# A change to a kernel

A Trainium2 kernel in Tile. Each change is traced through the code before it is run; then its result is given, and at the end why.

## The inputs

From the reference program:

~~~python
D_MODEL = 1024
BATCH = 1
SEQ = 256
DEPTH = 1
N_META = 16
CONV_CH = 512
CONV_KERNEL = 31
RWKV_WIDTH = 512
RWKV_HEAD = 64
RWKV_HEADS = RWKV_WIDTH // RWKV_HEAD
RANK_W = 64
RANK_A = 64
RANK_G = 128
N_BRANCH = 2
SHIFT_TOTAL = 3 * RWKV_WIDTH + RANK_W + RANK_A + RANK_G
IN_SPLITS = [CONV_CH, 2 * CONV_CH, 2 * CONV_CH + SHIFT_TOTAL]
IN_TOTAL = 2 * CONV_CH + SHIFT_TOTAL + N_BRANCH * D_MODEL
RWKV_SPLITS = [RWKV_WIDTH, 2 * RWKV_WIDTH, 3 * RWKV_WIDTH, 3 * RWKV_WIDTH + RANK_W, 3 * RWKV_WIDTH + RANK_W + RANK_A]
PEER_HEADS = 8
PEER_NKEYS = 128
PEER_EXPERTS = PEER_NKEYS * PEER_NKEYS
PEER_DHALF = 128
PEER_TOPK = 16
TOK_BLOCK = 256
RMS_EPS = 1e-6
LN_EPS = 1e-5
GN_EPS = 64e-5
DEPTH_2 = 2
N_MEM = 256
GLA_HEADS = 6
GLA_DK = 64
GLA_DV = 128
GLA_K = GLA_HEADS * GLA_DK
GLA_V = GLA_HEADS * GLA_DV
GLA_GATE_RANK = 16
GLA_TAU = 16.0
GLA_CHUNK = 64
SB_HEADS = 12
SB_DIM = 64
SB_W = SB_HEADS * SB_DIM
SB_BLOCK = 128
MEM_HEADS = 4
MEM_DIM = 64
PEER_KEYS = 128
def setup_inputs(seed=0):
    out = dict(first_inputs(seed))
    for name, value in second_inputs(seed + 1).items():
        if name != "x":
            out[name + "_2"] = value
    return out
def setup_inputs(seed=0):
    import zlib
    import numpy as np
    out = dict(_drawn_inputs(seed))
    spreads = {}
    factors = {'g_mix': 2.885,
     'conv_b': 2.915,
     'conv_ln_g': 3.823,
     'conv_ln_b': 3.883,
     'w_up': 6.371,
     'k_k': 3.321,
     'k_a': 2.985,
     'gn_g': 4.021,
     'gn_b': 4.138,
     'g_final': 4.083,
     'mem_2': 3.422,
     'a_b_gate_2': 4.829,
     'a_head_g_2': 4.441,
     'a_w_mem_kv_2': 3.774,
     'b_w_mem_kv_2': 4.361}
    for name, (base, spread) in spreads.items():
        noise = np.random.default_rng([zlib.crc32(name.encode()), seed]).standard_normal(out[name].shape)
        drawn = base * np.exp(spread * noise) if base else spread * noise
        out[name] = __import__('jax').numpy.asarray(drawn.astype(out[name].dtype))
    for name, factor in factors.items():
        out[name] = (out[name] * factor).astype(out[name].dtype)
    return out
~~~

## The kernel

This version passes the check below. Parts that the changes do not touch are left out, as marked.

~~~python
from contextlib import ExitStack, nullcontext
import concourse.bass as bass
import concourse.tile as tile
from concourse import mybir
F32 = mybir.dt.float32
F32R = mybir.dt.float32r
U32 = mybir.dt.uint32
I32 = mybir.dt.int32
AF = mybir.ActivationFunctionType
OP = mybir.AluOpType
AX = mybir.AxisListType
PSUM = bass.MemoryType.PSUM
TAIL = 3
PACE = 1
RAW, PARTS = 4, 3
FMIN = -3.4028234663852886e38
RMS_EPS, LN_EPS, GN_EPS = 1e-6, 1e-5, 64e-5
def offsets(spec):
    o, n = {}, 0
    for name, w in spec:
        o[name] = slice(n, n + w)
        n += w
    return o, n
VEC1 = [("g_mix", 8), ("g_ffn", 8), ("conv_b", 4), ("conv_ln_g", 4), ("conv_ln_b", 4), ("mu", 14), ("w0", 4),
        ("a0", 4), ("k_k", 4), ("k_a", 4), ("r_k", 4), ("gn_g", 4), ("gn_b", 4), ("conv_w", 124)]
# ... lines 26 to 29 left out
class Net:
    def __init__(self, ctx, nc, tc):
        self.nc, self.tc = nc, tc
        self.cst = ctx.enter_context(tc.tile_pool(name="cst", bufs=1))
        self.sp = ctx.enter_context(tc.tile_pool(name="sp", bufs=PARTS))
        self.xp = ctx.enter_context(tc.tile_pool(name="xp", bufs=1))
        self.ps = ctx.enter_context(tc.tile_pool(name="ps", bufs=2, space=PSUM))
        iota_i = self.sp.tile([128, 128], I32, tag="raw", name="iota_i", bufs=RAW)
# ... lines 38 to 40 left out
        col_i = self.sp.tile([128, 1], I32, tag="raw", name="col_i", bufs=RAW)
        nc.gpsimd.iota(col_i, pattern=[[0, 1]], base=0, channel_multiplier=1)
        self.col = self.cst.tile([128, 1], F32, name="col")
        nc.vector.tensor_copy(self.col, col_i)
        self.ident = self.cst.tile([128, 128], F32, name="ident")
        self.ready = nc.vector.tensor_scalar(self.ident, self.iota, self.col, None, op0=OP.is_equal)
        self.vec2 = self.mark = None
        self.los = []
# ... lines 49 to 55 left out
            self.eps[e] = t
        warm = self.cst.tile([128, 1], F32, name="warm")
        nc.scalar.activation(warm, self.eps[RMS_EPS], AF.Sqrt)
    def stream(self, ap, n=1024):
        nc = self.nc
        raw = self.sp.tile([128, n], F32, tag="raw", name="raw", bufs=RAW)
        nc.sync.dma_start(raw, ap)
        self.chore(self.share)
        hi = self.sp.tile([128, n], F32R, tag="hi", name="hi")
# ... lines 65 to 71 stand in the diff
        while self.due >= 1 and self.chores:
            self.chores.pop(0)()
            self.due -= 1
        self.due = min(self.due, 1.0)
    def clear(self, G):
        assert not self.chores
        v = G.rearrange("(p n) o -> p (n o)", p=128).rearrange("p (i r n) -> p i r n", r=2, n=256)
        z = self.zero[:, None, :].to_broadcast([128, 2, 256])
        for i in range(32):
            self.chores.append(lambda d=v[:, i]: self.nc.sync.dma_start(d, z))
    def behind(self):
        return self.tc.issue_after(self.mark.ins) if self.mark is not None else nullcontext()
    def split(self, hi, lo, src):
        nc = self.nc
        nc.scalar.copy(hi, src)
        nc.vector.tensor_tensor(lo, src, hi.bitcast(F32), op=OP.subtract)
    def mm3(self, out, lh, ll, rh, rl, start, stop):
        mm = self.nc.tensor.matmul
        mm(out, lh, rh, start=start, stop=False)
        mm(out, lh, rl, start=False, stop=False)
        mm(out, ll, rh, start=False, stop=stop)
    def mm8(self, out, hi, lo, xh, xl):
        for i, (l, r) in enumerate(((hi, xh), (hi, xl), (lo, xh))):
# ... lines 95 to 97 left out
    def proj_T(self, wblk, xh, xl, n):
        hi, lo = self.stream(wblk)
        pa = self.ps.tile([128, 512], F32, tag="a", name="pz", bufs=4)
        if self.mark is not None:
            self.mm8(pa[:, :n], hi, lo, xh, xl)
            return pa[:, :n]
        for c in range(8):
            s = slice(c * 128, c * 128 + 128)
            self.mm3(pa[:, :n], hi[:, s], lo[:, s], xh[:, c], xl[:, c], c == 0, c == 7)
        return pa[:, :n]
    def proj_T4(self, wblk, xh, xl):
        hi, lo = self.stream(wblk)
        pa = self.ps.tile([128, 2, 256], F32, tag="a", name="pz4", bufs=4)
        for j in range(2):
            for c in range(4):
                s = slice((j * 4 + c) * 128, (j * 4 + c) * 128 + 128)
                self.mm3(pa[:, j], hi[:, s], lo[:, s], xh[:, c], xl[:, c], c == 0, c == 3)
        return pa
    def proj_nat(self, wrows, xh, xl, order=None):
        order = order or range(wrows.shape[0])
        po = [self.ps.tile([128, 512], F32, tag="y", name="po", bufs=4) for i in range(4)]
        self.acc_nat(po, order, lambda c: (xh[:, c], xl[:, c], *self.stream(wrows[c])))
        return po
    def acc_nat(self, po, order, get):
        mm = self.nc.tensor.matmul
        order = list(order)
        nk = len(order)
        def step(k, q, xh, xl, hi, lo):
            ts = slice((q // 2) * 128, (q // 2) * 128 + 128)
            h = slice((q % 2) * 512, (q % 2) * 512 + 512)
            f, l = k == 0, k == nk - 1
            mm(po[q], xh[:, ts], hi[:, h], start=f, stop=False)
            mm(po[q], xh[:, ts], lo[:, h], start=False, stop=False)
            mm(po[q], xl[:, ts], hi[:, h], start=False, stop=l)
# ... lines 132 to 152 left out
    def to_xT(self, nat, xh, xl, col, diag=None, gvec=None, pool=None, n=128, halves=(0, 1), tag="a", defer=None):
        nc = self.nc
        for half in halves:
            pt = self.ps.tile([128, 4, 128], F32, tag=tag, name="ptr", bufs=4)
            for c in range(4):
                cc = half * 4 + c
                x = nat[:, cc * 128:cc * 128 + 128]
                if diag is None:
                    nc.tensor.transpose(pt[:, c, :n], x, self.ident[:n, :n])
                else:
                    nc.tensor.matmul(pt[:, c, :n], x, diag, start=True, stop=True)
            h = slice(half * 4, half * 4 + 4)
            src = pt[:, :, :n]
            if gvec is not None:
                xf = pool.tile([128, 4, 128], F32, tag="xf", name="xf", bufs=6)
                self.mark = nc.vector.tensor_tensor(xf[:, :, :n], src, gvec[:, h, None].to_broadcast([128, 4, n]),
                                                    op=OP.mult)
                src = xf[:, :, :n]
            hi, lo = xh[:, h, col:col + n], xl[:, h, col:col + n]
            if defer is None:
                self.split(hi, lo, src)
            else:
                nc.scalar.copy(hi, src)
                defer.append(lambda lo=lo, hi=hi, src=src: nc.vector.tensor_tensor(lo, src, hi.bitcast(F32),
                                                                                   op=OP.subtract))
    def bmask(self, pool, tp):
        nc, V = self.nc, self.nc.vector
# ... lines 180 to 183 left out
        V.tensor_scalar(pi, pi, 63, None, op0=OP.bitwise_and)
        x = tp.tile([128, 64], I32, name="xorm")
        V.tensor_tensor(x, ci, pi.to_broadcast([128, 64]), op=OP.bitwise_xor)
# ... lines 187 to 192 left out
        V.tensor_scalar(cm, self.col, 64.0, -64.0, op0=OP.is_ge, op1=OP.mult)
        V.tensor_tensor(cm, cm, self.col, op=OP.add)
        m = {}
        for name, op in (("gt", OP.is_gt), ("ge", OP.is_ge), ("lt", OP.is_lt), ("eq", OP.is_equal)):
            m[name] = pool.tile([128, 64], F32, name="m" + name)
            V.tensor_scalar(m[name], self.iota[:, :64], cm, None, op0=op)
        def new(name, k, val, other):
            m[name] = pool.tile([128, 64], F32, name=name)
            V.scalar_tensor_tensor(m[name], xf[:, k], float(val), other, op0=OP.is_equal, op1=OP.mult)
        for k in range(1, 6):
            new(f"lo{k}", k, 1, m["lt"])
        new("up0", 0, 1, m["gt"])
        m["h64"] = pool.tile([128, 128], F32, name="h64")
        hc = tp.tile([128, 128], F32, name="hc")
        V.tensor_scalar(hc, self.iota, 64.0, None, op0=OP.is_ge)
        V.tensor_scalar(cm, self.col, 64.0, None, op0=OP.is_ge)
        V.tensor_scalar(m["h64"], hc, cm, None, op0=OP.is_equal)
        return m
    def block1(self, a, xh_out, xl_out, stop=None):
        nc, tc = self.nc, self.tc
        V, S, PE = nc.vector, nc.scalar, nc.tensor
        NE = 0.60653065971263342
        with ExitStack() as ctx:
            mp = ctx.enter_context(tc.tile_pool(name="mp", bufs=1))
            vec = mp.tile([128, NV1], F32, name="vec")
# ... lines 218 to 225 stand in the diff
                    n = 16 if tt == 0 else 128
                    xi = st.tile([128, 1024], F32, tag="xi", name="xi", bufs=3)
                    nc.sync.dma_start(xi[:n], a["meta"] if tt == 0 else a["x"][tt * 128 - 128:tt * 128])
                    xs_.append((tt, n, xi))
                    if tt == 1:
                        nc.sync.dma_start(vec, a["vec1"])
                late = []
                for tt, n, xi in xs_:
                    with tc.issue_after(self.ready.ins):
# ... lines 235 to 240 left out
            cd = ctx.enter_context(tc.tile_pool(name="cd", bufs=1))
# ... lines 242 to 244 left out
            V.tensor_scalar(omu, vc("mu"), -1.0, 1.0, op0=OP.mult, op1=OP.add)
            zf = f1.tile([128, 14, 272], F32, name="zf")
            for n, i in enumerate((4, 5, 6, 7, 12, 13, 0, 1, 2, 3, 8, 9, 10, 11)):
# ... lines 248 to 252 left out
                S.copy(z[:, 1:], pz)
                S.activation(zf[:, i], pz, AF.Copy, scale=omu[:, i:i + 1])
                V.scalar_tensor_tensor(zf[:, i], z[:, 0:272], vc("mu", i), zf[:, i], op0=OP.mult, op1=OP.add)
            r_, k_, v_ = zf[:, 0:4], zf[:, 4:8], zf[:, 8:12]
            self.clear(a["G"][0])
            self.share = 2
            with tc.issue_after(self.los[5].ins):
# ... lines 260 to 262 left out
            on = mp.tile([128, 128], F32, name="on")
            nc.gpsimd.memset(on, 1.0 / 512)
            cu = cd.tile([128, 4, 302], F32, name="cu")
            nc.gpsimd.memset(cu[:, :, 0:30], 0.0)
            acc = mp.tile([128, 4, 256], F32, name="acc")
            def gate_proj(i):
                t = mp.tile([128, 256], F32, tag="gt", name="gt", bufs=2)
                S.copy(t, self.proj_T(a["w_in"][22 + i], xh[:, :, 16:], xl[:, :, 16:], 256))
                nc.gpsimd.dma_start(gates[:, i], t)
            def cw(j, i):
                return vec[:, VO1["conv_w"].start + j * 4 + i:VO1["conv_w"].start + j * 4 + i + 1]
            gates = self.dr.tile([128, 16, 256], F32, name="gates")
            def filler():
                for i in range(4):
                    pz = self.proj_T(a["w_in"][4 + i], xh, xl, 272)
                    S.activation(cu[:, i, 30:], pz, AF.Sigmoid)
                    yield
                    pz = self.proj_T(a["w_in"][i], xh, xl, 272)
                    V.tensor_tensor(cu[:, i, 30:], cu[:, i, 30:], pz, op=OP.mult)
                    yield
                for i in range(4):
                    for j in range(31):
                        V.scalar_tensor_tensor(acc[:, i], cu[:, i, 16 + j:272 + j], cw(j, i),
                                               acc[:, i] if j else vc("conv_b", i).to_broadcast([128, 256]),
# ... lines 287 to 328 left out
            hs = mp.tile([128, 4, 8], F32, name="hs")
# ... lines 330 to 334 left out
            pt = self.ps.tile([128, 4, 128], F32, tag="y", name="pt8", bufs=4)
# ... lines 336 to 384 left out
            H = (slice(0, 64), slice(64, 128))
# ... lines 386 to 436 left out
            def yp(nm):
                return self.ps.tile([128, 4, 64], F32, tag="y", name="yp" + nm, bufs=4)
            def prepare(ci):
                nm = f"c{ci}"
                rw = lambda tag, bufs=5: ch.tile([128, 4, 64], F32, tag=tag, name=tag + nm, bufs=bufs)
                D = {}
# ... lines 443 to 447 left out
                    V.tensor_tensor(D[out], pl, bc4(m["gt"]), op=OP.mult)
# ... lines 449 to 454 left out
                A = D["A"]
                W = rw("W")
                V.tensor_tensor(W, A, bc4(m["up0"]), op=OP.mult)
                V.tensor_tensor(W, bc4(m["eq"]), W, op=OP.subtract)
# ... lines 459 to 461 left out
                    tiles(pm, (W, m["eq"]))
# ... lines 463 to 475 left out
                for x in ("bb", "kb", "vv"):
                    pt = yp(nm)
                    tiles(pt, (o[x], m["eq"]))
# ... lines 479 to 482 left out
            def sequence(first, last, st):
                for ci in range(first, last):
                    D = pre[ci]
# ... lines 486 to 498 left out
                    if ci != 4:
                        pt = yp(nm)
# ... lines 501 to 585 left out
    def rows(self, pool, src, tag):
        t = pool.tile([128, 1024], F32, tag=tag, name="row" + tag)
        self.nc.gpsimd.dma_start(t, src.partition_broadcast(128))
        return t
    def load_res(self, pool, h):
        s = []
        for tt in range(2):
# ... lines 593 to 596 left out
    def add_rms(self, pool, s, po, grow, xh, xl, norm=False):
        V = self.nc.vector
        late = []
        for tt in range(2):
            t = s[tt]
            H = [slice(i * 512, i * 512 + 512) for i in range(2)]
            for i in range(2):
                V.tensor_tensor(t[:, H[i]], t[:, H[i]], po[2 * tt + i], op=OP.add)
            r, dg = self.rms_diag(pool, [t[:, h] for h in H], 128)
            tg = pool.tile([128, 1024], F32, tag="tgr", name="tgr", bufs=2)
            for h in H:
                self.mark = V.tensor_tensor(tg[:, h], t[:, h], grow[:, h], op=OP.mult)
            if xh is not None:
                self.to_xT(tg, xh, xl, tt * 128, dg, tag="ay"[tt], defer=late)
            if norm:
                late.append(lambda t=t, tg=tg, r=r: self.nc.gpsimd.tensor_scalar(t, tg, r, None, op0=OP.mult))
        with self.behind():
            for f in late:
                f()
    def add_ln(self, pool, s, po, a, which, xh=None, xl=None, dst=None):
        nc, V = self.nc, self.nc.vector
        l, j = which
        grow = self.rows(pool, a["ln_rows"][(l * 2 + j) * 2], "g")
        brow = self.rows(pool, a["ln_rows"][(l * 2 + j) * 2 + 1], "b")
        H = [slice(i * 512, i * 512 + 512) for i in range(2)]
        late = []
        for tt in range(2):
            t = s[tt]
            st = pool.tile([128, 2, 6], F32, tag="lnst", name="lnst", bufs=2)
            mv = pool.tile([128, 4], F32, tag="lnmv", name="lnmv", bufs=2)
            for i, c in enumerate(H):
                V.scalar_tensor_tensor(t[:, c], t[:, c], ALPHA, po[2 * tt + i], op0=OP.mult, op1=OP.add)
                V.bn_stats(st[:, i], t[:, c])
            V.bn_aggr(mv[:, 0:2], st)
            nc.scalar.activation(mv[:, 2:3], mv[:, 1:2], AF.Sqrt, bias=self.eps[LN_EPS])
            for c in H:
                V.scalar_tensor_tensor(t[:, c], t[:, c], mv[:, 0:1], grow[:, c], op0=OP.subtract, op1=OP.mult)
            V.reciprocal(mv[:, 3:4], mv[:, 2:3])
            for i, c in enumerate(H):
                self.mark = V.scalar_tensor_tensor(t[:, c], t[:, c], mv[:, 3:4], brow[:, c], op0=OP.mult, op1=OP.add)
                if xh is not None:
                    self.to_xT(t, xh, xl, tt * 128, halves=(i,), tag="ay"[tt], defer=late)
                else:
                    nc.sync.dma_start(dst[tt * 128:tt * 128 + 128, c], t[:, c])
            if xh is not None and dst is not None:
                nc.gpsimd.dma_start(dst[tt * 128:tt * 128 + 128], t)
        with self.behind():
            for f in late:
                f()
    def mem_kv(self, mp, a, wk, wv):
        nc, S = self.nc, self.nc.scalar
        mh, ml = (mp.tile([128, 8, 256], F32R, name="mem" + x) for x in "hl")
        for i in range(2):
            raw = self.sp.tile([128, 4, 256], F32, tag="raw", name="memr", bufs=RAW)
# ... lines 651 to 657 left out
        for c4 in range(2):
            hi, lo = self.stream(wv[c4])
# ... lines 660 to 668 left out
    def mem_attention(self, mp, kT, vm, qmT, fh, fl_):
        nc, V, S, PE = self.nc, self.nc.vector, self.nc.scalar, self.nc.tensor
        mT = mp.tile([128, 2, 256], F32, name="moT")
        pT = {(pr, h): mp.tile([128, 2, 256], F32, name=f"mpT{pr}{h}") for pr in range(2) for h in range(2)}
        def finish(pr, h, tt, e):
            ts = slice(tt * 128, tt * 128 + 128)
            pt = self.ps.tile([128, 2, 128], F32, tag="a", name="pmt", bufs=4)
# ... lines 676 to 679 left out
        for pr in range(2):
            for h in range(2):
                H = slice(h * 64, h * 64 + 64)
# ... lines 683 to 699 left out
        for pr in range(2):
            po = self.ps.tile([128, 512], F32, tag="a", name="pmo", bufs=4)
            for h in range(2):
                H = slice(h * 64, h * 64 + 64)
# ... lines 704 to 709 left out
    def proj_v(self, wrows, xh, xl, out, fill):
        po = [self.ps.tile([128, 512], F32, tag="y", name="po", bufs=4) for i in range(4)]
        for c in range(8):
            hi, lo = self.stream(wrows[c], 768)
# ... lines 714 to 722 left out
        for tt in range(2):
            self.nc.scalar.copy(out[:, tt, :512], po[2 * tt])
            self.nc.scalar.copy(out[:, tt, 512:], po[2 * tt + 1][:, :256])
    def mixer_a(self, a, first, xh, xl, xh_out, xl_out, dst):
        nc, tc = self.nc, self.tc
        V, S, PE = nc.vector, nc.scalar, nc.tensor
        v2 = self.vec2
        with tc.tile_pool(name="fa", bufs=1) as fp, tc.tile_pool(name="mm", bufs=1) as mm, \
                tc.tile_pool(name="ma", bufs=1) as mp:
# ... lines 732 to 736 left out
            hi, lo = self.stream(a["a_w_glr"], 128)
# ... lines 738 to 796 left out
            for hd in range(6):
                p, H = hd // 2, slice((hd % 2) * 64, (hd % 2) * 64 + 64)
                pa = self.ps.tile([128, 2, 128], F32, tag="y", name="pat", bufs=4)
# ... lines 800 to 804 left out
            for tt in range(2):
                pt = self.ps.tile([128, 3, 128], F32, tag="y", name="pkt", bufs=4)
# ... lines 807 to 810 left out
            for n in range(3):
                T = slice((n % 2) * 64, (n % 2) * 64 + 64)
                pd = self.ps.tile([128, 3, 128], F32, tag="y", name="pdu", bufs=4)
                for p in range(3):
                    for h in range(2):
                        H = slice(h * 64, h * 64 + 64)
# ... lines 817 to 826 left out
            for hd in range(6):
                p, H = hd // 2, slice((hd % 2) * 64, (hd % 2) * 64 + 64)
# ... lines 829 to 839 left out
            hs, hsT = self.head_select(mp)
# ... lines 841 to 861 left out
    def head_select(self, mp):
        nc = self.nc
        hs = mp.tile([128, 8, 8], F32, name="hs")
# ... lines 865 to 869 left out
    def mixer_b(self, a, first, xh, xl, xh_out, xl_out, dst):
        nc, tc = self.nc, self.tc
        V, S, PE = nc.vector, nc.scalar, nc.tensor
        with tc.tile_pool(name="fb", bufs=1) as fp, tc.tile_pool(name="mm", bufs=1) as mm, \
                tc.tile_pool(name="mb", bufs=1) as mp:
# ... lines 875 to 880 left out
            for i in range(2):
                S.copy(qm[:, i], self.proj_T(W[6 + i], xh, xl, 256))
            gen = self.mem_attention(mm, *kv, qm, fh, fl_)
            fill = lambda: next(gen, None)
# ... lines 885 to 888 left out
            V.tensor_scalar(tri, self.iota, self.col, None, op0=OP.is_le)
            one = mp.tile([128, 128], F32, name="one")
            nc.gpsimd.memset(one, 1.0)
            mk3 = mp.tile([128, 3, 128], F32, name="mk3")
            for i in range(2):
                V.tensor_scalar(mk3[:, i], self.iota, self.col, None, op0=OP.is_gt)
# ... lines 895 to 899 left out
            def softplus(g):
                G = slice(6 * g, 6 * g + 6)
                S.activation(sp[:, G], zz[:, G], AF.Abs)
                S.activation(sp[:, G], sp[:, G], AF.Exp, scale=-1.0)
                S.activation(sp[:, G], sp[:, G], AF.Ln, bias=1.0)
                V.scalar_tensor_tensor(sp[:, G], zz[:, G], 0.0, sp[:, G], op0=OP.max, op1=OP.add)
                for hd in range(6 * g, 6 * g + 6):
                    V.tensor_tensor(d2(sp[:, hd, 0:256]), d2(sp[:, hd, 0:256]), mk3[:, 0:2], op=OP.mult)
            for p in range(6):
                S.activation(q[:, p], self.proj_T(W[p], xh, xl, 256), AF.Copy, scale=0.125)
                fill()
                S.copy(k[:, p], self.proj_T(W[8 + p], xh, xl, 256))
                fill()
                for j in range(2):
                    hd, H = 2 * p + j, slice(j * 64, j * 64 + 64)
                    pz = self.ps.tile([128, 512], F32, tag="y", name="psz", bufs=4)
                    PE.matmul(pz[:, 0:128], k[H, p, 0:128], q[H, p, 0:128], start=True, stop=True)
                    PE.matmul(pz[:, 128:256], k[H, p, 128:256], q[H, p, 128:256], start=True, stop=True)
                    PE.matmul(pz[:, 256:384], k[H, p, 0:128], q[H, p, 128:256], start=True, stop=True)
                    S.copy(zz[:, hd], pz[:, :384])
# ... lines 920 to 922 left out
            for p in range(6):
                po = self.ps.tile([128, 512], F32, tag="y", name="pso", bufs=4)
                for j in range(2):
                    hd, H = 2 * p + j, slice(j * 64, j * 64 + 64)
                    pr = self.ps.tile([128, 512], F32, tag="a", name="psr", bufs=4)
# ... lines 928 to 931 left out
                    V.tensor_tensor(z, z, pr[:, :384], op=OP.subtract)
                    S.activation(z, z, AF.Exp)
                    V.scalar_tensor_tensor(d2(z), d2(z), 1.0, mk3, op0=OP.min, op1=OP.mult)
                    vs = slice(hd * 64, hd * 64 + 64)
                    PE.matmul(po[H, 0:128], v[:, 0, vs], z[:, 0:128], start=True, stop=True)
                    PE.matmul(po[H, 128:256], v[:, 0, vs], z[:, 256:384], start=True, stop=False)
                    PE.matmul(po[H, 128:256], v[:, 1, vs], z[:, 128:256], start=False, stop=True)
                S.copy(o[:, p], po[:, :256])
                if p % 2:
                    Q = slice(p - 1, p + 1)
# ... lines 942 to 948 stand in the diff
        with ExitStack() as ctx:
            cp = ctx.enter_context(tc.tile_pool(name="cp", bufs=1))
            wp = ctx.enter_context(tc.tile_pool(name="wp", bufs=2))
            C = cp.tile([128, 128 * 256], F32, name="C")
            C3 = C.rearrange("p (b t) -> p b t", t=256)
            base = NS * 256
            def scr(n, off):
                return C[:, base + off: base + off + n]
            S = [scr(2048, 2048 * i).rearrange("p (g n) -> p g n", n=128) for i in range(2)]
            tmp = scr(1024, 5120)
            small = [scr(1920, 6144 + 1920 * i) for i in range(2)]
            cand = [scr(512, 512 * i) for i in range(2)]
            eq = scr(4096, 1024)
            views = [self.topk_views(s_) for s_ in small]
            state = {"ub": 0, "tok": 256}
            SYNC = mybir.DependencyInfo(mybir.DependencyClass.Sync, mybir.DependencyReason.DATA)
            last = []
# ... lines 966 to 1005 stand in the diff
                    B = wp.tile([128, 4, 128], F32, tag="B", name="B")
                    pg = self.ps.tile([128, 4, 128], F32, tag="y", name="pg", bufs=4)
                    V.tensor_tensor(B, self.iota[:, None, :].to_broadcast([128, 4, 128]),
                                    idT[:, 1, t1:t1 + 4, None].to_broadcast([128, 4, 128]), op=OP.is_equal)
                    for j in range(4):
                        t = t1 + j
                        i1, gg = idT[:, 0, t:t + 1], idT[:, 2, t:t + 1]
                        if j < dve_a:
                            V.tensor_scalar(A[:, j], self.iota, i1, gg, op0=OP.is_equal, op1=OP.mult)
                        else:
                            nc.scalar.activation(A[:, j], self.iota, AF.Abs, bias=idT[:, 3, t:t + 1])
                            nc.scalar.activation(A[:, j], A[:, j], AF.Relu, scale=idT[:, 4, t:t + 1], bias=gg)
                        nc.tensor.matmul(pg[:, j], B[:, j], A[:, j], start=True, stop=True)
                    pT = pg.rearrange("p t b -> p b t")
                    n = state["ub"]
                    if n < 128:
                        nc.scalar.copy(C3[:, n:, t0:t0 + 4], pT[:, n:])
# ... lines 1023 to 1039 stand in the diff
                nc.sync.dma_start(raw, skT[i])
                sk.append(raw)
            def score(g, qT):
                pg = self.ps.tile([128, 2, 128], F32, tag="y", name="pscore", bufs=4)
                for tt in range(2):
                    nc.tensor.matmul(pg[:, tt], qT[:, tt * 128:tt * 128 + 128],
                                     sk[g // 8][:, (g % 8) * 128:(g % 8) * 128 + 128], start=True, stop=True)
                for tt in range(2):
                    nc.scalar.copy(S[tt][:, g], pg[:, tt])
            for g in range(16):
                hi, lo = self.stream(wq[g])
                if g == PARTS:
                    self.mark = None
                pa = self.ps.tile([128, 512], F32, tag="a", name="pq", bufs=4)
                if g < 2:
                    self.mm8(pa[:, :256], hi, lo, xh, xl)
                else:
                    for c in range(8):
                        s = slice(c * 128, c * 128 + 128)
                        self.mm3(pa[:, :256], hi[:, s], lo[:, s], xh[:, c], xl[:, c], c == 0, c == 7)
                if g:
                    score(g - 1, qT)
# ... lines 1062 to 1068 stand in the diff
            if Gnext is not None:
                self.clear(Gnext)
                self.share = 0.25
            for b in range(128):
# ... lines 1073 to 1086 stand in the diff
            py = [self.ps.tile([128, 512], F32, tag="y", name="py", bufs=4) for i in range(4)]
            Gv = G.rearrange("(p b t) o -> p b (t o)", p=128, t=128)
            gate = [None]
            def vstep(b):
                if b % 4 == 0:
                    gate[0] = wp.tile([128, 4, 128], F32, tag="A", name="gate")
                    after(nc.gpsimd.dma_start(gate[0], Gv[:, b:b + 4]))
                hi, lo = self.stream(v[b])
                with tc.issue_after(self.los[-1].ins):
                    V.tensor_tensor(C3[:, b, :128], C3[:, b, :128], gate[0][:, b % 4], op=OP.mult)
                ch = wp.tile([128, 256], F32R, tag="ch", name="ch", bufs=TAIL)
                cl = wp.tile([128, 256], F32R, tag="cl", name="cl", bufs=TAIL)
                self.split(ch, cl, C3[:, b])
                return ch, cl, hi, lo
            self.acc_nat(py, range(128), vstep)
        return py
    def topk_views(self, s):
# ... lines 1104 to 1115 stand in the diff
        V.max(v[:, 0:8], src)
        V.max_index(i[:, 0:8], v[:, 0:8], src)
        V.match_replace(r, v[:, 0:8], src, FMIN)
        V.max(v[:, 8:16], r)
        V.max_index(i[:, 8:16], v[:, 8:16], r)
    def topk1(self, w, S, tmp, i):
# ... lines 1122 to 1149 stand in the diff
        V.tensor_scalar(cu[:, 1], bif, 2, None, op0=OP.logical_shift_right)
        V.tensor_copy(cf, cu)
        a, b = cf[:, 0], cf[:, 1]
# ... lines 1153 to 1184 stand in the diff
def blk4(w):
    d, n = w.shape
    return w.reshape(4, 128, n // 256, 2, 128).transpose(2, 1, 3, 0, 4).reshape(n // 256, 128, 1024)
def cols(v):
    return v.reshape(-1, 128).T
def prep(I):
    import numpy as np
    g = lambda n: np.asarray(I[n])
    src = {"g_mix": g("g_mix")[0], "g_ffn": g("g_ffn")[0], "conv_b": g("conv_b")[0], "conv_ln_g": g("conv_ln_g")[0],
           "conv_ln_b": g("conv_ln_b")[0], "mu": g("mu_shift")[0], "w0": g("w0")[0], "a0": g("a0")[0],
           "k_k": g("k_k")[0], "k_a": g("k_a")[0], "r_k": g("r_k")[0].reshape(-1), "gn_g": g("gn_g")[0],
           "gn_b": g("gn_b")[0], "conv_w": g("conv_w")[0].reshape(-1)}
    A = {}
    A["vec1"] = np.concatenate([cols(src[n]) for n, _ in VEC1], axis=1)
    A["x"] = g("x")[0]
    A["meta"] = g("meta_tokens")
    A["w_in"] = blk(g("w_in")[0])
    A["wa_up"] = np.concatenate([g("w_up")[0], g("a_up")[0]], axis=0)
    A["g_up"] = g("g_up")[0]
    A["w_conv_out"] = blk4(g("w_conv_out")[0])
    A["w_rwkv_out"] = blk4(g("w_rwkv_out")[0])
    A["w_o"] = g("w_o")[0].reshape(8, 128, 1024)
    rows = np.concatenate([np.stack([g("ln_g_2"), g("ln_b_2")], axis=2).reshape(8, 1024)], axis=0)
    A["ln_rows"] = rows
    A["g_final_row"] = g("g_final")
    A["g_ffn_row"] = g("g_ffn")[0]
    src = {"b_gate": g("a_b_gate_2")[0], "head_g": g("a_head_g_2")[0].reshape(-1)}
    for l in range(2):
        for j in range(2):
            src[f"ln{l}{j}g"], src[f"ln{l}{j}b"] = g("ln_g_2")[l, j], g("ln_b_2")[l, j]
    A["vec2"] = np.concatenate([cols(src[n]) for n, _ in VEC2], axis=1)
    A["memT"] = g("mem_2")[0].T.reshape(8, 128, 256).transpose(1, 0, 2)
    w = g("a_w_in_2")[0]
    A["a_w_inT"] = blk(np.concatenate([w[:, :768], w[:, 1536:2304], w[:, 2320:2576]], axis=1))
    A["a_w_glr"] = w[:, 2304:2320].reshape(8, 128, 16).transpose(1, 0, 2).reshape(128, 128)
    A["a_w_v"] = w[:, 768:1536].reshape(8, 128, 768)
    A["a_w_gate2"] = g("a_w_gate2_2")[0]
    A["a_w_out"] = g("a_w_out_2")[0].reshape(8, 128, 1024)
    kv = g("sb_w_kv_2")
    A["b_wT"] = blk(np.concatenate([g("b_w_in_2")[0], kv[:, :768]], axis=1))
    A["b_w_v"] = kv[:, 768:].reshape(8, 128, 768)
    A["b_w_out"] = g("b_w_out_2")[0].reshape(8, 128, 1024)
    for n in "ab":
        w = g(n + "_w_mem_kv_2")[0]
        A[n + "_w_mk"] = blk(w[:, :256])
        A[n + "_w_mv"] = w[:, 256:].reshape(2, 4, 128, 256).transpose(0, 2, 1, 3).reshape(2, 128, 1024)
    def peer_in(l, wq, sk, u, v):
        A[f"wq{l}"] = blk(wq)
        A[f"sk{l}"] = sk.reshape(2, 8, 128, 128).transpose(0, 3, 1, 2).reshape(2, 128, 1024)
        A[f"u{l}"] = u.reshape(128, 128, 8, 128).transpose(0, 3, 2, 1).reshape(128, 128, 1024)
        A[f"v{l}"] = v.reshape(128, 128, 1024)
# ... lines 1236 to 1238 left out
            peer_in(l + 1, g("peer_w_q_2")[l], g("peer_subkeys_2")[l], g("peer_u_2")[l], g("peer_v_2")[l])
    return {k: np.ascontiguousarray(v) for k, v in A.items()}
def build(nc, tc, a):
    with ExitStack() as ctx:
        n = Net(ctx, nc, tc)
        n.vec2 = n.cst.tile([128, NV2], F32, name="vec2")
        dr = ctx.enter_context(tc.tile_pool(name="dr", bufs=1, space=bass.MemoryType.DRAM))
        n.dr = dr
        hs = [dr.tile([256, 1024], F32, name=f"h{i}") for i in range(3)]
# ... lines 1248 to 1274 stand in the diff
def kernel(**inputs):
    import concourse.bacc as _bacc
    from concourse.bass_utils import run_bass_kernel_spmd as _run
    nc = _bacc.Bacc("TRN2", target_bir_lowering=False, num_devices=1)
    arrays, aps = {}, {}
    for name, v in prep(inputs).items():
        arrays[f"in_{name}_dram"] = v
        aps[name] = nc.dram_tensor(f"in_{name}_dram", v.shape, mybir.dt.from_np(v.dtype), kind="ExternalInput").ap()
    out = nc.dram_tensor("out_0_dram", (256, 1024), F32, kind="ExternalOutput").ap()
# ... lines 1284 to 1288 left out
~~~

## The check

Each version is built for the chip and then run in the instruction-level simulator with its race detector on. The run must end, and the outputs must be finite and agree with the reference within bounds. A version can fail by a data race, a semaphore race, a deadlock, NaN or inf, wrong values, a read of memory that it has not written, or a refusal by the build. The simulator fills memory that was never written with NaN and refuses most reads of bytes that still belong to an earlier tile. Tile gives a tile its slot at its first write; tiles of one tag take their slots in the order in which the code first writes them, while other ready work may be reordered; a deadlock over slots is found when the kernel is built.

## Change 1, to the kernel above

~~~diff
--- before.py
+++ after.py
@@ -65,7 +65,10 @@
         lo = self.sp.tile([128, n], F32R, tag="lo", name="lo")
         nc.scalar.copy(hi, raw)
         with self.behind():
-            self.los.append(nc.vector.tensor_tensor(lo, raw, hi.bitcast(F32), op=OP.subtract))
+            for i in range(0, n, 512):
+                p = slice(i, min(i + 512, n))
+                sub = nc.vector.tensor_tensor(lo[:, p], raw[:, p], hi[:, p].bitcast(F32), op=OP.subtract)
+            self.los.append(sub)
         return hi, lo
     def chore(self, n):
         self.due += n
@@ -218,8 +221,8 @@
             def vc(name, i=None):
                 s = VO1[name]
                 return vec[:, s] if i is None else vec[:, s.start + i:s.start + i + 1]
-            xh = self.xp.tile([128, 8, 272], F32R, tag="xh", name="xh1")
-            xl = self.xp.tile([128, 8, 272], F32R, tag="xl", name="xl1")
+            xx = self.xp.tile([128, 8, 2, 272], F32R, tag="x", name="x1")
+            xh, xl = xx[:, :, 0], xx[:, :, 1]
             with tc.tile_pool(name="st", bufs=1) as st:
                 xs_ = []
                 for tt in (1, 2, 0):
@@ -942,7 +945,7 @@
                     self.split(fh[:, Q], fl_[:, Q], o[:, Q])
             po = self.proj_nat(a["b_w_out"], fh, fl_, (6, 7, 0, 1, 2, 3, 4, 5))
             self.add_ln(fp, res, po, a, (1, 0), xh_out, xl_out, dst)
-    def peer(self, xh, xl, wq, skT, uT, v, G, Gnext=None, rate=1.5, dve_a=2):
+    def peer(self, xh, xl, xx, wq, skT, uT, v, G, Gnext=None, rate=1.5, dve_a=2):
         nc, tc = self.nc, self.tc
         V = nc.vector
         NS = 88
@@ -966,40 +969,7 @@
             def after(i):
                 for j in last:
                     tc.add_manual_dep(i.ins, j.ins.name, SYNC, reason="adds of the head before")
-            def background():
-                for g in range(16):
-                    for tt in range(2):
-                        yield from self.topk1(views[tt], S[tt], tmp, 2 * g + tt)
-                yield from self.topk2(views[0], cand[0], tmp, eq)
-                pick = views[0]["pick"]
-                idx = wp.tile([128, 128], U32, tag="idx", name="idx", bufs=1)
-                gts = wp.tile([128, 128], F32, tag="gts", name="gts", bufs=1)
-                V.tensor_copy(gts, pick[:, 2])
-                V.tensor_scalar(pick[:, 0], pick[:, 0], 128.0, self.col, op0=OP.mult, op1=OP.add)
-                V.scalar_tensor_tensor(pick[:, 0], pick[:, 1], 16384.0, pick[:, 0], op0=OP.mult, op1=OP.add)
-                V.tensor_copy(idx, pick[:, 0])
-                for h in range(8):
-                    now = []
-                    for k in range(16 * h, 16 * h + 16):
-                        i = nc.gpsimd.indirect_dma_start(
-                            G, bass.IndirectOffsetOnAxis(ap=idx[:, k:k + 1], axis=0), gts[:, k:k + 1], None,
-                            compute_op=OP.add)
-                        for j in now:
-                            tc.declare_no_dep(i.ins, j.ins, reason="distinct experts of a head")
-                        after(i)
-                        now.append(i)
-                    last[:] = now
-                yield 0.8
-                yield from self.topk2(views[1], cand[1], tmp, eq)
-                pick = views[1]["pick"]
-                pt = self.ps.tile([128, 512], F32, tag="y", name="pt", bufs=4)
-                for i in range(3):
-                    nc.tensor.transpose(pt[:, i * 128:i * 128 + 128], pick[:, i], self.ident)
-                idT = wp.tile([128, 5, 128], F32, tag="idT", name="idT", bufs=1)
-                nc.scalar.copy(idT[:, 0:3].rearrange("p a b -> p (a b)"), pt[:, :384])
-                V.tensor_scalar(idT[:, 3], idT[:, 0], -1.0, None, op0=OP.mult)
-                V.tensor_scalar(idT[:, 4], idT[:, 2], -1.0, None, op0=OP.mult)
-                yield 1.0
+            def gates():
                 for t0 in range(252, 127, -4):
                     t1 = t0 - 128
                     A = wp.tile([128, 4, 128], F32, tag="A", name="A")
@@ -1023,17 +993,63 @@
                     V.tensor_tensor(C3[:, :n, t0:t0 + 4], C3[:, :n, t0:t0 + 4], pT[:, :n], op=OP.mult)
                     state["tok"] = t0
                     yield 0.6 + 0.26 * dve_a + 0.06 + 0.00416 * n
-            bg = background()
-            debt = [0.0]
-            def pull(budget):
+            idx = wp.tile([128, 128], U32, tag="idx", name="idx", bufs=1)
+            gts = wp.tile([128, 128], F32, tag="gts", name="gts", bufs=1)
+            idT = wp.tile([128, 5, 128], F32, tag="idT", name="idT", bufs=1)
+            def scatter(hf):
+                K = slice(64 * hf, 64 * hf + 64)
+                pick = views[0]["pick"]
+                V.tensor_copy(gts[:, K], pick[:, 2, K])
+                V.tensor_scalar(pick[:, 0, K], pick[:, 0, K], 128.0, self.col, op0=OP.mult, op1=OP.add)
+                V.scalar_tensor_tensor(pick[:, 0, K], pick[:, 1, K], 16384.0, pick[:, 0, K], op0=OP.mult, op1=OP.add)
+                V.tensor_copy(idx[:, K], pick[:, 0, K])
+                for h in range(4 * hf, 4 * hf + 4):
+                    now = []
+                    for k in range(16 * h, 16 * h + 16):
+                        i = nc.gpsimd.indirect_dma_start(
+                            G, bass.IndirectOffsetOnAxis(ap=idx[:, k:k + 1], axis=0), gts[:, k:k + 1], None,
+                            compute_op=OP.add)
+                        for j in now:
+                            tc.declare_no_dep(i.ins, j.ins, reason="distinct experts of a head")
+                        after(i)
+                        now.append(i)
+                    last[:] = now
+                yield 0.7
+            def spread():
+                pick = views[1]["pick"]
+                pt = self.ps.tile([128, 512], F32, tag="y", name="pt", bufs=4)
+                for i in range(3):
+                    nc.tensor.transpose(pt[:, i * 128:i * 128 + 128], pick[:, i], self.ident)
+                nc.scalar.copy(idT[:, 0:3].rearrange("p a b -> p (a b)"), pt[:, :384])
+                V.tensor_scalar(idT[:, 3], idT[:, 0], -1.0, None, op0=OP.mult)
+                V.tensor_scalar(idT[:, 4], idT[:, 2], -1.0, None, op0=OP.mult)
+                yield 1.0
+                yield from gates()
+            jobs = [[], []]
+            for tt in range(2):
+                for hf in range(2):
+                    for g in range(8 * hf, 8 * hf + 8):
+                        jobs[tt].append((g + 1, self.topk1(views[tt], S[tt], tmp, 2 * g + tt)))
+                    jobs[tt].append((8 * hf + 8, self.topk2(views[tt], cand[tt], tmp, eq, 4 * hf)))
+                    if tt == 0:
+                        jobs[tt].append((8 * hf + 8, scatter(hf)))
+            jobs[1].append((16, spread()))
+            debt, now_ = [0.0], [None]
+            def pull(budget, scored=16):
                 debt[0] += budget
                 with tc.issue_after(self.los[-PACE].ins):
                     while debt[0] > 0:
-                        c = next(bg, None)
+                        if now_[0] is None:
+                            q = next((q for q in jobs if q and q[0][0] <= scored), None)
+                            if q is None:
+                                debt[0] = 0.0
+                                return
+                            now_[0] = q.pop(0)[1]
+                        c = next(now_[0], None)
                         if c is None:
-                            return False
-                        debt[0] -= c
-                return True
+                            now_[0] = None
+                        else:
+                            debt[0] -= c
             sk = []
             for i in range(2):
                 raw = self.sp.tile([128, 1024], F32, tag="raw", name="skr", bufs=RAW)
@@ -1062,7 +1078,7 @@
                 qT = wp.tile([128, 256], F32, tag="act", name="qT")
                 nc.scalar.copy(qT, pa[:, :256])
                 if g > 1:
-                    pull(rate)
+                    pull(rate, g - 1)
             score(15, qT)
             while self.chores:
                 self.chore(1)
@@ -1073,14 +1089,27 @@
                 pull(rate)
                 hi, lo = self.stream(uT[b])
                 pa = self.ps.tile([128, 512], F32, tag="a", name="pu", bufs=4)
-                for c in range(8):
-                    s = slice(c * 128, c * 128 + 128)
-                    self.mm3(pa[:, :256], hi[:, s], lo[:, s], xh[:, c], xl[:, c], c == 0, c == 7)
+                src = pa
+                if any(jobs) or now_[0]:
+                    for c in range(8):
+                        s = slice(c * 128, c * 128 + 128)
+                        self.mm3(pa[:, :256], hi[:, s], lo[:, s], xh[:, c], xl[:, c], c == 0, c == 7)
+                else:
+                    for c in range(8):
+                        s = slice(c * 128, c * 128 + 128)
+                        nc.tensor.matmul(pa, hi[:, s], xx[:, c].rearrange("p x n -> p (x n)"), start=c == 0, stop=False)
+                    for c in range(8):
+                        s = slice(c * 128, c * 128 + 128)
+                        nc.tensor.matmul(pa[:, 256:], lo[:, s], xh[:, c], start=False, stop=c == 7)
+                    src = wp.tile([128, 256], F32, tag="A", name="sum")
+                    nc.scalar.copy(src, pa[:, 256:])
+                    with tc.issue_after(self.los[-1].ins):
+                        V.tensor_tensor(src, src, pa[:, :256], op=OP.add)
                 tm = state["tok"]
-                nc.scalar.activation(C3[:, b, :tm], pa[:, :tm], AF.Gelu)
+                nc.scalar.activation(C3[:, b, :tm], src[:, :tm], AF.Gelu)
                 if tm < 256:
                     act = wp.tile([128, 256], F32, tag="act", name="act")
-                    nc.scalar.activation(act[:, tm:], pa[:, tm:256], AF.Gelu)
+                    nc.scalar.activation(act[:, tm:], src[:, tm:256], AF.Gelu)
                     V.tensor_tensor(C3[:, b, tm:], C3[:, b, tm:], act[:, tm:], op=OP.mult)
                 state["ub"] = b + 1
             pull(1e9)
@@ -1104,12 +1133,12 @@
         return {
             "tv": s[:, 0:256].rearrange("p (g j) -> p g j", j=16),
             "ti": s[:, 256:512].bitcast(U32).rearrange("p (g j) -> p g j", j=16),
-            "tif": s[:, 512:768].rearrange("p (c h j) -> p c h j", c=2, j=16),
+            "tif": s[:, 512:768].rearrange("p (f c h j) -> p f c h j", f=2, c=2, j=16),
             "bv": s[:, 768:896].rearrange("p (h k) -> p h k", k=16),
             "bi": s[:, 896:1024].bitcast(U32).rearrange("p (h k) -> p h k", k=16),
             "pick": s[:, 1024:1408].rearrange("p (a n) -> p a n", a=3),
-            "cu": s[:, 1408:1664].bitcast(U32).rearrange("p (c n) -> p c n", c=2),
-            "cf": s[:, 1664:1920].rearrange("p (c n) -> p c n", c=2),
+            "cu": s[:, 1408:1664].bitcast(U32).rearrange("p (f c n) -> p f c n", f=2, c=2),
+            "cf": s[:, 1664:1920].rearrange("p (f c n) -> p f c n", f=2, c=2),
         }
     def top16(self, v, i, src, r):
         V = self.nc.vector
@@ -1122,28 +1151,30 @@
         g = i // 2
         self.top16(w["tv"][:, g], w["ti"][:, g], S[:, g], tmp[:, (i % 8) * 128:(i % 8) * 128 + 128])
         yield 1.0
-    def topk2(self, w, cand, tmp, eq):
+    def topk2(self, w, cand, tmp, eq, h0):
         nc = self.nc
         V = nc.vector
-        tv, ti, tif, bv, bi = w["tv"], w["ti"], w["tif"], w["bv"], w["bi"]
-        pick, cu, cf = w["pick"], w["cu"], w["cf"]
+        H, N = slice(h0, h0 + 4), slice(16 * h0, 16 * h0 + 64)
+        bv, bi, pick = w["bv"][:, H], w["bi"][:, H], w["pick"][:, :, N]
+        tif, cu, cf = (w[x][:, h0 // 4] for x in ("tif", "cu", "cf"))
+        tv4 = w["tv"].rearrange("p (h c) j -> p h c j", c=2)[:, H]
+        ti4 = w["ti"].rearrange("p (h c) j -> p h c j", c=2)[:, H]
         for c in range(2):
-            V.tensor_copy(tif[:, c], ti.rearrange("p (h c) j -> p h c j", c=2)[:, :, c])
-        tv4 = tv.rearrange("p (h c) j -> p h c j", c=2)
-        c3 = cand.rearrange("p (h n) -> p h n", h=8)
+            V.tensor_copy(tif[:, c], ti4[:, :, c])
+        c3 = cand[:, :256].rearrange("p (h n) -> p h n", h=4)
         for a0, a1, nb, o in ((0, 1, 16, 0), (1, 4, 8, 16), (4, 8, 4, 40), (8, 16, 1, 56)):
             n = a1 - a0
             V.tensor_tensor(c3[:, :, o:o + n * nb].rearrange("p h (a b) -> p h a b", b=nb),
-                            tv4[:, :, 0, a0:a1, None].to_broadcast([128, 8, n, nb]),
-                            tv4[:, :, 1, None, 0:nb].to_broadcast([128, 8, n, nb]), op=OP.add)
-        yield 1.2
-        for h in range(8):
+                            tv4[:, :, 0, a0:a1, None].to_broadcast([128, 4, n, nb]),
+                            tv4[:, :, 1, None, 0:nb].to_broadcast([128, 4, n, nb]), op=OP.add)
+        yield 0.9
+        for h in range(4):
             self.top16(bv[:, h], bi[:, h], c3[:, h], tmp[:, h * 64:h * 64 + 64])
             yield 0.7
         gt = pick[:, 2].rearrange("p (h k) -> p h k", k=16)
-        V.tensor_tensor(gt, bv, bv[:, :, 0:1].to_broadcast([128, 8, 16]), op=OP.subtract)
+        V.tensor_tensor(gt, bv, bv[:, :, 0:1].to_broadcast([128, 4, 16]), op=OP.subtract)
         nc.scalar.activation(pick[:, 2], pick[:, 2], AF.Exp)
-        pf, t, u = (tmp[:, 512 + 128 * i:640 + 128 * i] for i in range(3))
+        pf, t, u = (tmp[:, 512 + 64 * i:576 + 64 * i] for i in range(3))
         bif = bi.rearrange("p h k -> p (h k)")
         V.tensor_copy(pf, bif)
         V.tensor_scalar(cu[:, 0], bif, 3, None, op0=OP.logical_shift_right)
@@ -1153,32 +1184,33 @@
         V.tensor_scalar(t, a, -1.0, 0.0, op0=OP.add, op1=OP.max)
         V.scalar_tensor_tensor(t, b, -6.0, t, op0=OP.add, op1=OP.max)
         V.scalar_tensor_tensor(a, pf, -48.0, t, op0=OP.add, op1=OP.max)
-        yield 1.5
+        yield 1.2
         V.tensor_scalar(t, a, 8.0, 8.0, op0=OP.mult, op1=OP.add)
         V.scalar_tensor_tensor(t, a, 16.0, t, op0=OP.mult, op1=OP.min)
         V.tensor_scalar(u, a, 4.0, 24.0, op0=OP.mult, op1=OP.add)
         V.scalar_tensor_tensor(u, a, 48.0, u, op0=OP.add, op1=OP.min)
         V.tensor_tensor(t, t, u, op=OP.min)
         V.tensor_tensor(b, pf, t, op=OP.subtract)
-        yield 1.1
-        r16 = lambda t: t.rearrange("p (n k) -> p n k", k=16)
-        e2 = eq.rearrange("p (j n) -> p j n", j=16)
+        yield 0.9
+        e = eq[:, :2048].rearrange("p (j n k) -> p j n k", j=16, k=16)
+        cfn = cf.rearrange("p c n -> p (c n)").rearrange("p (n k) -> p n k", k=16)
         tj = tif.rearrange("p c h j -> p (c h) j")
         for j in range(16):
-            V.scalar_tensor_tensor(r16(e2[:, j]), r16(cf.rearrange("p c n -> p (c n)")), float(j),
-                                   tj[:, :, j, None].to_broadcast([128, 16, 16]), op0=OP.is_equal, op1=OP.mult)
+            V.scalar_tensor_tensor(e[:, j], cfn, float(j), tj[:, :, j, None].to_broadcast([128, 8, 16]),
+                                   op0=OP.is_equal, op1=OP.mult)
             if j % 4 == 3:
-                yield 1.3
-        e3 = eq.rearrange("p (j n) -> p n j", j=16)
-        for i in range(4):
-            N = slice(i * 64, i * 64 + 64)
-            V.tensor_reduce(pick[:, 0:2].rearrange("p c n -> p (c n)")[:, N], e3[:, N], axis=AX.X, op=OP.add)
-            yield 1.1
-        sm = t[:, 0:8]
+                yield 1.1
+        for n in (1024, 512, 256):
+            V.tensor_tensor(eq[:, :n], eq[:, :n], eq[:, n:2 * n], op=OP.add)
+            if n > 256:
+                yield 0.0012 * n
+        V.tensor_tensor(pick[:, 0:2], eq[:, 0:128].rearrange("p (c n) -> p c n", c=2),
+                        eq[:, 128:256].rearrange("p (c n) -> p c n", c=2), op=OP.add)
+        sm = t[:, 0:4]
         V.tensor_reduce(sm, gt, axis=AX.X, op=OP.add)
         V.reciprocal(sm, sm)
-        V.tensor_tensor(gt, gt, sm[:, :, None].to_broadcast([128, 8, 16]), op=OP.mult)
-        yield 0.5
+        V.tensor_tensor(gt, gt, sm[:, :, None].to_broadcast([128, 4, 16]), op=OP.mult)
+        yield 1.2
 def blk(w):
     d, n = w.shape
     return w.reshape(d // 128, 128, n // 128, 128).transpose(2, 1, 0, 3).reshape(n // 128, 128, d)
@@ -1248,27 +1280,28 @@
         a["h1"] = hs[0]
         a["G"] = [dr.tile([128 * 128 * 128, 1], F32, name=f"G{l}") for l in range(3)]
         def xt():
-            return [n.xp.tile([128, 8, 256], F32R, tag="x" + x, name="x" + x) for x in "hl"]
+            t = n.xp.tile([128, 8, 2, 256], F32R, tag="x", name="x")
+            return t[:, :, 0], t[:, :, 1], t
         def peer(l, x):
             return n.peer(*x, a[f"wq{l}"], a[f"sk{l}"], a[f"u{l}"], a[f"v{l}"], a["G"][l],
                           a["G"][l + 1] if l < 2 else None)
         x = xt()
-        n.block1(a, *x)
+        n.block1(a, *x[:2])
         nc.gpsimd.dma_start(n.vec2, a["vec2"])
         py = peer(0, x)
         x, y = xt(), xt()
         def first_a(fp):
             s = n.load_res(fp, hs[0])
-            n.add_rms(fp, s, py, n.rows(fp, a["g_final_row"], "g"), *x, norm=True)
+            n.add_rms(fp, s, py, n.rows(fp, a["g_final_row"], "g"), *x[:2], norm=True)
             return s
-        n.mixer_a(a, first_a, *x, *y, hs[1])
+        n.mixer_a(a, first_a, *x[:2], *y[:2], hs[1])
         py = peer(1, y)
         x, y = xt(), xt()
         def first_b(fp):
             s = n.load_res(fp, hs[1])
-            n.add_ln(fp, s, py, a, (0, 1), *x)
+            n.add_ln(fp, s, py, a, (0, 1), *x[:2])
             return s
-        n.mixer_b(a, first_b, *x, *y, hs[2])
+        n.mixer_b(a, first_b, *x[:2], *y[:2], hs[2])
         py = peer(2, y)
         with tc.tile_pool(name="fc", bufs=1) as fp:
             n.add_ln(fp, n.load_res(fp, hs[2]), py, a, (1, 1), dst=a["out"])
~~~

### Trace

1. Hunks in order.
 - `stream`: the `lo` subtraction is cut into column pieces of at most 512; `los` holds the last piece.
 - `block1`: `xh` and `xl` become halves of one `xx` tile, tag "x".
 - `peer`: new parameter `xx`. `background` is split into `scatter`, `spread` and `gates`, and queued in `jobs` with score thresholds. idx, gts and idT are allocated up front. `pull(rate, g - 1)` passes the scored count.
 - u loop: a second path uses a 512-wide moving operand, plus a "sum" tile of tag "A".
 - `topk_views`: tif, cu and cf gain an f axis.
 - `topk2`: works on four heads, uses `eq[:, :2048]`, and replaces the reduce by tree adds.
 - `build`: `xt` returns three views.

2. `stream`. For n=1024 the pieces are 0:512 and 512:1024. For n=768 they are 0:512 and 512:768, and for n=128 one piece 0:128. Every column of `lo` is written, and `sub` is always bound. An edge on the last piece likely still stands for both. Closed.

3. Tag "x", bufs=1. The `block1` tile takes 8·2·272·4 = 17408 bytes, equal to the two former tiles of 8704. Does `y` need its slot while `x` is live? `y` is first written in the final `add_ln` or `to_xT`, after the projections that read `x`. The two halves die together, so no cycle appears.

4. Wide matmul. `xx[:, c].rearrange("p x n -> p (x n)")` has strides 256 and 1, so it is one run of 512 F32R, and `pa` is one 2 KiB bank. The c=0 start covers all 512 columns. Later matmuls add hi·xh to 0:256 and hi·xl to 256:512. `lo·xh` then adds to 256:512 without start, where the bits are set. Columns 0:256 never see stop=True. The Trainium skill's PSUM page says last_mm has no observable effect, so the chip is unaffected. The sum is a ScalarE copy followed by a VectorE add with one PSUM input, which is legal. "sum" is 1 KiB in a 2 KiB slot of tag "A", and the gates' A tiles are finished by then.

5. `topk_views` sizes. tif is 2·2·4·16 = 256, and cu and cf are 2·2·64 = 256 each. All match their ranges. `cf.rearrange` to 128 and then (n k) gives 8×16, matching tj of 8 rows.

6. Tree add. `eq[:, :2048]` holds 16 j-planes of 128. The passes with n=1024, 512 and 256 leave 256 columns, and the final add of 0:128 and 128:256 covers c·64+n. The arithmetic is right, provided the planes stay intact between writes and reads.

7. Who else owns those bytes? Offsets in scratch, in floats:
 - S[0] is 0..2048 and S[1] is 2048..4096, 128 per group.
 - `cand = [scr(512, 512 * i)...]` is 0..512 and 512..1024.
 - `eq = scr(4096, 1024)` is 1024..5120.
 - tmp starts at 5120.

 The half used now is 1024..3072: S[0] groups 8..15 and S[1] groups 0..7. Formerly `topk2` followed all 32 topk1 calls, so S was dead. Now the first `topk2` has threshold 8.

8. Is cand safe? cand[0] uses 0..256 (S[0] groups 0, 1), and cand[1] uses 512..768 (S[0] groups 4, 5). jobs[0] is preferred, and its first eight topk1 calls precede either `topk2`. These bytes are dead by then.

9. Does eq get written before its S bytes are dead? Run `pull` with rate 1.5.
 - g=2, scored 1: tt0 group 0, tt1 group 0, debt −0.5.
 - g=3: tt0 group 1, debt 0.
 - The pattern repeats. g=8 gives tt0 group 6 and tt1 group 3. g=9, scored 8, gives tt0 group 7, debt 0.
 - g=10: `topk2` for tt0, hf 0 starts (0.9, then 0.7), debt −0.1.
 - g=11 and g=12: the remaining heads and the 1.2 section, debt −0.4.
 - g=13: the 0.9 section, then j=0..3 is written, debt −0.9.

 Plane j sits at 1024+128j, so j=0..3 overwrites S[0] groups 8..11. `score` has already stored these, and no topk1 has read them. Their topk1 jobs come later in jobs[0]. Real scores are lost on every schedule, because the overlap is in one tile C and program order is kept.

10. The reverse direction.
 - g=14: `score(13)` runs, then j=4..7 is written, debt −0.5.
 - g=15: `score(14)` stores S[0] group 14 at 1792, which is exactly plane j=6. Then j=8..11 is written over S[1] groups 0..3.
 - After the loop, `score(15)` stores at 1920, which is plane j=7.
 - b=0: j=12..15 is written over S[1] groups 4..7, which are unread, and the tree begins.

 Planes 6 and 7 now hold raw scores instead of masked indices. So pick[:, 0:2] becomes the index (dropped wherever rank 6 or 7 was chosen) plus two real-valued scores.

11. What consumes that? `scatter(0)` forms pick1·16384 + pick0·128 + col, converts it to U32 and uses it as a row of G, which has 2097152 rows. Valid values end at 127·16384 + 127·128 + 127. No bounds argument is given. There are 64·128 = 8192 indices per layer. Where the true second key is 127, a positive score sum above 1 − pick0/128 pushes the row past the end. Where it is 0 or was erased, a sum below −(pick0·128 + col)/16384 gives a negative float cast to unsigned. The first population is dozens, so a row outside G is very likely in the first peer. If all landed inside, weights would be added to wrong experts and tokens, and the result would be finite but wrong.

12. Remaining places, briefly. The idx halves K are separate columns, each written before its DMAs. `last` carries from hf 0 to hf 1. idT is first written in `spread`, and `gates` follows it. `pull(1e9)` drains all jobs before the v pass. `any(jobs) or now_[0]` tests leftover work properly.

13. Weighing. The overlap of eq with live S is certain and happens in every peer call. It cannot pass as correct, since groups 8..11 of S[0] are replaced by masked indices before they are ranked. No race is expected, because the accesses are ordered in program order. What shows first is the indirect DMA of `scatter(0)` with rows built from index plus score. A row beyond G should stop the run there. Should the simulator tolerate such rows, the outcome would be wrong values. The forecast is an out-of-bounds access, with wrong values close behind.

Verdict before the run: it reads memory that it has not written, or goes out of bounds (chance of passing: 3 in 100).

### Result

The version failed with a data race.

~~~text
RaceCondition: Single-core race (core 0)
READ(G0_93) without proper synchronization with prior op WRITE(G0_93) that updates DMASW4_49 to 48, but this READ only waited on DMASW4_49 >= 32. Both are SDMA packets (numbered per (queue, engine) ring, over the whole run, in the order their producers registered them): prior is packet #20 on SWDGE queue 0 (qPoolDynamic) engine 5; current is packet #21 on SWDGE queue 0 (qPoolDynamic) engine 5: same ring (engine 5), but no packet from #20 up to (not including) #21 carries DMB, and a bit on the later packet itself orders nothing before it. Remedy: DMB on the earlier packet (or one between them)  [cut]
Prior Instruction I-4754 :  PL DMACopy wait:S[DVE_49]>=641 out=[dt.float32@G0_93_set:[[1, 2097152], [1, 1]]] in=[dt.float32@gts_3927_set:[[128, 128], [1, 1]], dt.uint32@idx_3926_set:[[128, 128], [1, 1]], R[Pool_last_index_4752]] queue=qPoolDynamic mode=Copy oob_is_err=True cce_op=AluOpType.add single_packet=False ant_dge_precooked=False  update:S[DMASW4_49]+=16
Current Instruction I-4757 :  PL DMACopy wait:S[DMASW5_49]>=32 out=[dt.float32@G0_93_set:[[1, 2097152], [1, 1]]] in=[dt.float32@gts_3927_set+1:[[128, 128], [1, 1]], dt.uint32@idx_3926_set+1:[[128, 128], [1, 1]], R[Pool_last_index_4755]] queue=qPoolDynamic mode=Copy oob_is_err=True cce_op=AluOpType.add single_packet=False ant_dge_precooked=False  update:S[DMASW5_49]+=16
~~~

## Trying a fix

Steps 9 to 11 found it: `eq` overlaps live `S`. The spoiled `idx` breaks the "distinct experts of a head" promise, so I-4754 (column 0, DMASW4_49 to 48) and I-4757 (column 1) meet on G0_93. Blocks 80 to 87 of `C` are free meanwhile. The message is cut.

~~~diff
--- before.py
+++ after.py
@@ -962,5 +962,5 @@
             small = [scr(1920, 6144 + 1920 * i) for i in range(2)]
             cand = [scr(512, 512 * i) for i in range(2)]
-            eq = scr(4096, 1024)
+            eq = scr(2048, -2048)
             views = [self.topk_views(s_) for s_ in small]
             state = {"ub": 0, "tok": 256}
~~~

`eq` becomes columns 20480 to 22527 of `C`, clear of both score halves, so rows of one head are distinct again. The ranking jobs cost about 86 units at 1.5 per pull and end near b=45, before block 80 is stored and before `gates` writes there. `cand` covers only ranked groups. No space is added. The remaining risk is the wide matmul path, whose first 256 columns never receive stop. Chance of passing: 80 in 100.

The patched version passed the check.

The pass confirms that moving `eq` to columns 20480 to 22527 of `C` ends the fault; an equal row in the two adds was inferred, never printed. It is a cure: no order is added, and the split `topk2`, the early jobs and the wide path stay. It gives up slack: ranking has to end before block 80 is stored, instead of 88. `cand` still overlaps `S`, on groups already ranked. The patched version was not run on a chip.

## Why change 1 failed

Adds of one head are left unordered by `tc.declare_no_dep(..., reason="distinct experts of a head")`, which is sound only if the rows differ: distinct experts for one token, and `self.col` across tokens. Before the change every `topk1` ended before the first `topk2`, so `eq` over `S` was harmless and the indices were intact.

A chip would give wrong results (not run): the Trainium skill's DMA page says that an accumulate's write to the same bytes is lost when it lands between another one's read and its write, and the experts are wrong anyway.

The trace in hindsight. Steps 7 to 10 found the overlap, and a recount confirms the debts, the offsets and planes 6 and 7. Step 11 went wrong in choosing the symptom. It considered rows outside G (past the end, or from a negative float) and, inside G, "wrong experts and tokens"; it never asked whether two of the bad rows could be equal.

Step 13 then said "No race is expected, because the accesses are ordered in program order." That holds for tile C but not for the adds into G. The diff prints `for j in now:` with `tc.declare_no_dep(i.ins, j.ins, reason="distinct experts of a head")`, which removes the order between the 16 adds of a head and gives the condition it relies on. Of the order among the adds, step 12 looked only at `last`, which orders one head after another.

The out-of-range row was called very likely for the first peer; the run stopped at the first two adds of head 0 without reporting one. Whether a later add of the failing version would leave G is not run. The patched version passed.

To carry over. When a change can corrupt the indices of accumulating indirect DMAs, read every `declare_no_dep` among them and test whether its stated reason, here distinct rows within a head, still holds, before forecasting bounds errors or wrong values.
